# A change to a kernel

A Trainium2 kernel in raw Bass. Each change is traced through the code before it is run; then its result is given, and at the end why.

## The inputs

From the reference program:

~~~python
D_MODEL = 1024
BATCH = 1
SEQ = 512
DEPTH = 1
DEC_BATCH = 1
DEC_SEQ = 64
PAST_LEN = 512
CHUNK = 64
EPS = 1e-6
MIX_W = D_MODEL
SSD_W = MIX_W // 2
S5_W = MIX_W - SSD_W
SSD_HEAD_DIM = 64
SSD_HEADS = SSD_W // SSD_HEAD_DIM
SSD_GROUPS = 2
SSD_STATE = 128
CONV_K = 4
CONV_CH = SSD_W + 2 * SSD_GROUPS * SSD_STATE
S5_GROUP_CH = 16
S5_GROUPS = S5_W // S5_GROUP_CH
S5_STATE = 64
N_PROJ = SSD_W + CONV_CH + SSD_HEADS + S5_W
MEM_LEN = 256
X_HEADS = 4
X_HEAD_DIM = D_MODEL // X_HEADS
N_EXPERT_GROUPS = 4
EXPERTS_PER_GROUP = 8
N_EXPERTS = N_EXPERT_GROUPS * EXPERTS_PER_GROUP
TOP_K_INNER = 2
EXPERT_FF = 256
kernel_name = "hymba_ssd_s5_memxattn_hmoe_stream_step"
~~~

The reference program's inputs, by name, type and shape:

~~~text
x_prompt: float32 [1, 512, 1024]
x_sample: float32 [1, 64, 1024]
cache_conv: float32 [1, 1, 3, 1024]
state_ssd: float32 [1, 1, 8, 64, 128]
state_s5_re: float32 [1, 1, 32, 64]
state_s5_im: float32 [1, 1, 32, 64]
cache_mem_k: float32 [1, 1, 256, 4, 256]
cache_mem_v: float32 [1, 1, 256, 4, 256]
mem_prompt: float32 [1, 256, 1024]
norm_mix: float32 [1, 1024]
w_in: float32 [1, 1024, 2056]
conv_w: float32 [1, 4, 1024]
conv_b: float32 [1, 1024]
dt_bias: float32 [1, 8]
a_log: float32 [1, 8]
d_skip: float32 [1, 8]
ssd_norm: float32 [1, 512]
s5_a_re: float32 [1, 32, 64]
s5_a_im: float32 [1, 32, 64]
s5_log_dt: float32 [1, 32]
s5_b_re: float32 [1, 32, 64, 16]
s5_b_im: float32 [1, 32, 64, 16]
s5_c_re: float32 [1, 32, 16, 64]
s5_c_im: float32 [1, 32, 16, 64]
s5_d: float32 [1, 32, 16]
s5_w_glu: float32 [1, 512, 512]
w_out: float32 [1, 1024, 1024]
norm_x: float32 [1, 1024]
norm_mem: float32 [1, 1024]
w_q: float32 [1, 1024, 1024]
w_k: float32 [1, 1024, 1024]
w_v: float32 [1, 1024, 1024]
w_o: float32 [1, 1024, 1024]
norm_ffn: float32 [1, 1024]
w_router_group: float32 [1, 1024, 4]
b_router_group: float32 [1, 4]
w_router_expert: float32 [1, 1024, 4, 8]
b_router_expert: float32 [1, 4, 8]
w_gate: float32 [1, 32, 1024, 256]
w_up: float32 [1, 32, 1024, 256]
w_down: float32 [1, 32, 256, 1024]
norm_final: float32 [1024]
~~~

## The kernel

This version passes the check below. Parts that the changes do not touch are left out, as marked.

~~~python
from contextlib import ExitStack
import concourse.bass as bass
from concourse import mybir
ALU = mybir.AluOpType
ACT = mybir.ActivationFunctionType
AX = mybir.AxisListType
F32 = mybir.dt.float32
I32 = mybir.dt.int32
U32 = mybir.dt.uint32
P = 128
D = 1024
KD = D // P
NP, NS = 512, 64
T = NP + NS
TOK = [(0, 128), (128, 128), (256, 128), (384, 128), (512, 64)]
NT = len(TOK)
HALF = T // 2
EPS = 1e-6
SSD_W, S5_W = 512, 512
HEADS, HD, NST = 8, 64, 128
CONV_K, CONV_CH = 4, 1024
N_PROJ = 2056
COL_Z, COL_XBC, COL_DT, COL_U = 0, 512, 1536, 1544
GRP, GC, SN = 32, 16, 64
Q8 = 8
NJ = T // Q8
PAIRS = GRP // 2
SUP = NJ // 8
MEM, XH, XD = 256, 4, 256
NG, EG, NE, FF = 4, 8, 32, 256
CW = 256
# ... lines 32 to 36 left out
CAP = 80
# ... lines 38 to 42 left out
ROUTE_PARTS = ((0, T // 2), (T // 2, 4 * P), (4 * P, T))
# ... lines 44 to 58 left out
def plan_psum():
    plan = []
    def add(stage, who, *index):
        plan.append((stage, index, who))
# ... lines 63 to 70 left out
    for ri in range(2):
        add("cT", "act", ri)
    add("u", "act", 1, 0)
    for t in (3, 4):
        for h in range(2):
            add("xT", "act", t, h)
    for m in range(2, 4):
# ... lines 78 to 104 stand in the diff
                add("y", "act", i, g2)
        if i >= 1:
            for h in range(2):
# ... lines 108 to 190 left out
def build(nc, a, o):
    plan = plan_psum()
    job, rank, count = {}, {}, {"act": 0, "dve": 0}
    for j, (stage, index, who) in enumerate(plan):
# ... lines 195 to 201 left out
    with ExitStack() as ctx:
        def sb(name, shape, dt=F32):
            return ctx.enter_context(nc.sbuf_tensor(name, shape, dt))
        def sem(name):
            return ctx.enter_context(nc.semaphore(name))
# ... lines 207 to 214 left out
        reg_u = sb("region_u", [P, 5120])
        rows = sb("row_stage", [P, 3, D])
        ident = sb("ident", [P, P])
# ... lines 218 to 222 left out
        w_dt = sb("w_dt", [P, KD, HEADS])
# ... lines 224 to 231 left out
        dti = sb("s5_d_ident", [32, PAIRS * GC])
# ... lines 233 to 238 left out
        supr = sb("lam8_pow_re", [P, 8, PAIRS])
        supi = sb("lam8_pow_im", [P, 8, PAIRS])
        l8a = sb("lam8_same", [P, 2 * PAIRS])
        l8b = sb("lam8_cross", [P, 2 * PAIRS])
        s5p = sb("s5_params", [P, 5, PAIRS])
        s5s = sb("s5_scratch", [P, 20, PAIRS])
        s5f = sb("s5_final", [P, 4, PAIRS])
# ... lines 246 to 250 left out
        xT = act_a[:, :].rearrange("p (k t) -> p k t", k=KD)
        mix = act_b[:, :].rearrange("p (k t) -> p k t", k=KD)
        uT = mix[:, 4:8, :]
        xbc = conv[:, :].rearrange("p (k t) -> p k t", k=8)
        def view(reg, off, *shape):
            n = 1
            for s in shape:
                n *= s
            v = reg[:, off:off + n]
            if len(shape) == 2:
                return v.rearrange("p (a b) -> p a b", a=shape[0])
            if len(shape) == 3:
                return v.rearrange("p (a b c) -> p a b c", a=shape[0], b=shape[1])
            if len(shape) == 4:
                return v.rearrange("p (a b c d) -> p a b c d", a=shape[0], b=shape[1], c=shape[2])
            return v
        c_rows = view(reg_t, 0, 2, 4, 2, SN)
# ... lines 268 to 275 left out
        c_t = view(conv, 3328, 3, PAIRS, GC)
        bb = view(conv, 4096, 2, PAIRS, GC)
        R = view(reg_r, 0, 2, PAIRS, 8, GC)
# ... lines 279 to 285 stand in the diff
        sig = view(reg_u, 2048, 4, T)
        SS = view(reg_r, 0, 2 * PAIRS, NJ + 1)
        SSc = SS[:, :, 1:NJ + 1].rearrange("p a (s i) -> p a s i", i=8)
        h1 = view(reg_r, 2336, 2 * PAIRS, SUP)
        h2 = view(reg_r, 2624, 2 * PAIRS, SUP)
        h3 = view(reg_r, 2912, 2 * PAIRS, SUP)
        dtT = rows[0:HEADS, 0, 0:T]
        cv = [reg_u[:, 4352:4352 + CONV_OUT], rows[:, 2, 0:CONV_OUT]]
        s5row = view(reg_u, 4352, 4, P)
        conv_rows = view(reg_g, 0, 2, CONV_CH)
        ssd_buf = [reg_r, act_a]
        XDT = [view(r, 0, HEADS, HD) for r in ssd_buf]
        XDE = [view(r, 512, HEADS, HD) for r in ssd_buf]
        DU = [view(r, 1024, HEADS, P) for r in ssd_buf]
        MM = [view(r, 2048, HEADS, P) for r in ssd_buf]
# ... lines 301 to 319 left out
        xgT = [view(reg_t, 640 * i, KD, CAP) for i in range(2)]
# ... lines 321 to 337 left out
        ind, before = [rt(NT + 1, NE) for _ in range(2)]
# ... lines 339 to 355 left out
        banks = [ctx.enter_context(nc.psum_tensor(f"bank{i}", [P, 512], F32)) for i in range(8)]
        filled = sem("psum_filled")
        emptied = {"act": sem("emptied_by_act"), "dve": sem("emptied_by_dve")}
# ... lines 359 to 362 left out
        s5_loaded, vec_loaded, small_loaded = sem("s5_loaded"), sem("vec_loaded"), sem("small_loaded")
        gain_loaded = [sem("gain_loaded0"), sem("gain_loaded1")]
# ... lines 365 to 370 left out
        lam_ready, bb_ready, R_ready, G_ready, Gpool = [sem(n) for n in
            ("lam_ready", "bb_ready", "R_ready", "G_ready", "G_copied")]
        bd_ready, h_ready = sem("bd_ready"), sem("s5_states_ready")
        tap_ready, T_zero, T_ready = sem("tap_ready"), sem("T_zeroed"), sem("T_loaded")
# ... lines 375 to 408 left out
        def wait_filled(eng, *key):
            eng.wait_ge(filled, job[key] + 1)
            return bank_of(*key)
        def wait_emptied(eng, *key):
            who, n = rank[job[key]]
            eng.wait_ge(emptied[who], n)
# ... lines 415 to 432 stand in the diff
            return ring[:, c % SLOTS, :, :]
        def wait_chunk(eng, c):
            eng.wait_ge(ring_loaded[c % SLOTS], 16 * (c // SLOTS + 1))
        x_rows = [a["x_prompt"][0, t0:t0 + n, :] if t < 4 else a["x_sample"][0, :, :] for t, (t0, n) in enumerate(TOK)]
# ... lines 437 to 456 left out
        def wait_expert_chunk(eng, part, qq, s):
            eng.wait_ge(WSEM[s][part], 16 * qq + 16 * (WDENSE[3 * s + part] + 1))
# ... lines 459 to 467 left out
        def _(sp):
            def load_rows(n):
                sp.dma_start(rows[0:staged[n][1], ROW_SLOT[n], :], staged[n][0]).then_inc(row_loaded[ROW_SLOT[n]], 16)
            def load_chunk(c):
                if c >= SLOTS:
                    wait_filled(sp, *chunk_end[c - SLOTS])
                dst = slot(c).rearrange("p (k c) n -> p k (c n)", c=2) if c == CH_GLU else slot(c)
                sp.dma_start(dst, chunks[c]).then_inc(ring_loaded[c % SLOTS], 16)
            def load_gain(g, name):
                src = a[name] if name == "norm_final" else a[name].rearrange("o d -> (o d)")
                sp.dma_start(gain[:, g, :], src.partition_broadcast(P)).then_inc(gain_loaded[g], 16)
# ... lines 479 to 482 left out
            sp.dma_start(vec_rows[0:4, :], a["conv_w"].rearrange("o k c -> (o k) c")).then_inc(vec_loaded, 16)
            sp.dma_start(vec_rows[4:5, :], a["conv_b"]).then_inc(vec_loaded, 16)
            for copy in range(2):
# ... lines 486 to 491 stand in the diff
            load_chunk(1)
            sp.dma_start(w_dt[:, :, :], dram("w_in", "o (k p) n -> p (o k) n", p=P)[:, :, COL_DT:COL_DT + HEADS])\
                .then_inc(wdt_loaded, 16)
# ... lines 495 to 508 left out
            sp.wait_ge(tap_ready, 1)
            sp.wait_ge(T_zero, 1)
            for k in range(8):
                s = 7 - k
                for g2 in range(2):
                    sp.dma_start(Tm[GC * k:GC * (k + 1), g2::2, GC * s:P],
                                 tap[GC * g2:GC * (g2 + 1), :, 0:P - GC * s]).then_inc(T_ready, 16)
            for c in range(CH_GLU, CH_GLU + SLOTS):
                if c == CH_GLU + 4:
                    sp.wait_ge(h_ready, 1)
# ... lines 519 to 547 left out
            def load_part(qq, i, s, part):
                if isinstance(qq, int) and qq == 0:
                    wait_filled(sp, *WFREE[3 * s + part])
# ... lines 551 to 556 left out
                sp.dma_start(WSET[s][part], experts_of[part][bass.ds(SETS * i + s, 1), :, :]
                             .rearrange("e p n -> p (e n)")).then_inc(WSEM[s][part], 16)
# ... lines 559 to 575 left out
            for t, (t0, L) in enumerate(TOK):
# ... lines 577 to 582 left out
                dst = o["y_prompt"][0, t0:t0 + L, :] if t < 4 else o["y_sample"][0, :, :]
                sp.dma_start(dst, src).then_inc(y_stored[t % 3], 16)
# ... lines 585 to 589 left out
        def _(pool):
            n = [0]
            def step(ins):
                n[0] += 1
                return ins.then_inc(pstep, 1)
            def sync():
                pool.wait_ge(pstep, n[0])
# ... lines 597 to 620 left out
            def over_k(v):
                return v.unsqueeze(2).to_broadcast([P, PAIRS, 9, GC])
            for part, (c1, p1, c2, p2) in enumerate(((0, powr, 2, powi), (1, powi, 2, powr))):
                g = G[:, part].rearrange("p q (k c) -> p q k c", k=9)
                step(pool.tensor_tensor(g, over_k(c_t[:, c1]), over_c(p1), ALU.mult))
                step(pool.tensor_tensor(pa, over_k(c_t[:, c2]), over_c(p2), ALU.mult))
                sync()
# ... lines 628 to 641 stand in the diff
                    wait_filled(pool, "glu", 3, 1)
                    pool.wait_ge(da_ready, 1)
                if c >= 2:
                    wait_filled(pool, "seg", c - 2, 1)
                pool.tensor_tensor(DU[b][0:L, :, 0:L], da_v[0:L, c, :].unsqueeze(2).to_broadcast([L, HEADS, L]),
                                   tri_le[0:L, 0:L].unsqueeze(1).to_broadcast([L, HEADS, L]), ALU.mult)\
# ... lines 648 to 650 left out
                pool.tensor_tensor(xsd[b][:, :, 0:L], xbc[:, 0:4, XC[c]:XC[c] + L],
                                   dsk[:, :].unsqueeze(2).to_broadcast([P, 4, L]), ALU.mult).then_inc(xsd_ready, 1)
# ... lines 653 to 661 left out
            pool.iota(iot[:, CAP + NT:], [[-1, EG]], base=EG, channel_multiplier=0).then_inc(iota_ready, 1)
            wait_filled(pool, "pv", 2 * NT - 1)
            for b in range(2):
                pool.memset(xg[b][0:CAP], 0.0).then_inc(xg_zero, 1)
# ... lines 666 to 668 left out
            def gather(pp, i, b, reused=True):
# ... lines 670 to 672 left out
                pool.tensor_copy(cur_x[0:CAP, b:b + 1], idx_x[0:CAP, bass.ds(2 * i + b, 1)]).then_inc(gx_copied, 1)
                pool.wait_ge(gx_copied, 2 * pp + (b + 1))
                pool.sem_inc(waits_done, 1)
                pool.indirect_dma_start(
                    out=xg[b][0:CAP], out_offset=None, in_=xf_dram[:, :],
                    in_offset=bass.IndirectOffsetOnAxis(ap=cur_x[0:CAP, b:b + 1], axis=0),
                    bounds_check=T - 1, oob_is_err=False).then_inc(gathered[b], 16)
            def scatter(pp, i, b, reused=True):
# ... lines 681 to 683 left out
                pool.tensor_copy(cur_y[0:CAP, b:b + 1], idx_y[0:CAP, bass.ds(2 * i + b, 1)]).then_inc(gy_copied, 1)
# ... lines 685 to 688 left out
                pool.indirect_dma_start(
                    out=y2_dram[:, :], out_offset=bass.IndirectOffsetOnAxis(ap=cur_y[0:CAP, b:b + 1], axis=0),
                    in_=yo[b][0:CAP], in_offset=None,
                    bounds_check=2 * T - 1, oob_is_err=False).then_inc(scattered[b], 16)
# ... lines 693 to 714 left out
            pool.wait_ge(gain_loaded[0], 48)
# ... lines 716 to 720 left out
        def _(pe):
            def claim(*key):
                j = job[key]
                if j >= 8:
                    who, m = rank[j - 8]
                    pe.wait_ge(emptied[who], m)
                return banks[j % 8]
            def turn(out, in_):
                m = in_.shape[0]
                return pe.transpose(out, in_, ident[0:m, 0:m])
            def turn_rows(stage, t, first, L):
                for h in range(2):
                    ps = claim(stage, t, h)
                    if h == 0:
                        pe.wait_ge(normed, first + t + 1)
                    for k in range(4):
                        kk = 4 * h + k
                        s = ROW_SLOT[first + t] if first < NORM_H else t % 3
                        m = turn(ps[:, P * k:P * k + L], rows[0:L, s, P * kk:P * (kk + 1)])
# ... lines 740 to 756 left out
            def project_half(stage, c, mt, h, x):
                ps = claim(stage, mt, h)
                for k in range(KD):
                    m = pe.matmul(ps[:, 0:HALF], slot(c)[:, k, P * (mt % 2):P * (mt % 2 + 1)],
                                  x[:, k, HALF * h:HALF * (h + 1)], start=(k == 0), stop=(k == KD - 1))
                m.then_inc(filled, 1)
            def project(stage, first_chunk, m0, m1, x):
                for mt in range(m0, m1):
                    c = first_chunk + mt // 2
# ... lines 766 to 774 stand in the diff
                    wait_chunk(pe, CH_U + mt // 2)
                    project_half("u", CH_U + mt // 2, mt, h, xT)
            project_u(0, 0, 1)
            for ri in range(2):
                ps = claim("cT", ri)
                pe.wait_ge(s5_loaded, 16 * S5_LOADS)
                for i in range(4):
                    m = turn(ps[:, P * i:P * (i + 1)], c_rows[:, ri, i].rearrange("p a n -> p (a n)"))
                m.then_inc(filled, 1)
            project_u(0, 1, 2)
            turn_rows("xT", 3, NORM_X, P)
# ... lines 786 to 791 stand in the diff
                    pe.wait_ge(R_ready, 1)
                for i in range(4):
# ... lines 794 to 813 stand in the diff
                wait_emptied(pe, "ug", b // 2, b % 2)
                for qq in range(2):
                    q = 2 * b + qq
                    for ri in range(2):
                        for g2 in range(2):
                            off = (2 * qq + ri) * NJ
# ... lines 820 to 823 left out
            for b in range(4):
                ps = claim("tap", b)
                if b == 0:
                    pe.wait_ge(G_ready, 1)
                    pe.wait_ge(bd_ready, 4)
                for i in range(4):
                    q = 4 * b + i
                    for ri in range(2):
                        m = pe.matmul(ps[0:32, P * i:P * (i + 1)], bd[:, ri, q, :], G[:, ri, q, 0:P],
# ... lines 833 to 853 stand in the diff
                    pe.wait_ge(h_ready, 1)
                    pe.wait_ge(T_ready, 16 * 16)
                for g2 in range(2):
                    for qq in range(4):
                        g = 2 * (4 * i + qq) + g2
                        pe.matmul(ps[g2][0:NJ, P * qq:P * (qq + 1)], U[:, g, :], Tm[:, g, :],
                                  start=(qq == 0), stop=False, skip_group_check=True)
                for qq in range(4):
                    q = 4 * i + qq
                    for ri in range(2):
                        for g2 in range(2):
                            half = slice(SN * g2, SN * (g2 + 1))
# ... lines 866 to 882 left out
            wait_chunk(pe, CH_GLU)
# ... lines 884 to 908 left out
            def prep(c):
                t0, L = TOK[c]
# ... lines 911 to 942 left out
            def memory(stage, first_chunk, c):
                wait_chunk(pe, first_chunk + c)
# ... lines 945 to 1006 left out
            def turn_k(stage, k_rows):
                for b in range(4):
                    ps = claim(stage, b)
                    for i in range(2):
                        for t in range(2):
                            kk = 2 * b + i
                            off = MEM * i + P * t
                            m = turn(ps[:, off:off + P], k_rows[:, t, P * kk:P * (kk + 1)])
                    m.then_inc(filled, 1)
            memory("k_mem", CH_KV + 4, 3)
            wait_emptied(pe, "k_mem", 3, 1)
# ... lines 1018 to 1023 stand in the diff
                        c = first_chunk + 2 * h + cc
                        if t == 0:
                            wait_chunk(pe, c)
                        for k in range(KD):
                            m = pe.matmul(ps[0:L, CW * cc:CW * (cc + 1)], x[:, k, t0:t0 + L], slot(c)[:, k, :],
# ... lines 1029 to 1037 left out
            wait_chunk(pe, CH_Q)
# ... lines 1039 to 1042 left out
            for m, h in Q_FIRST:
                if h == 0:
                    wait_chunk(pe, CH_Q + m // 2)
# ... lines 1046 to 1089 left out
            for n in range(2 * NT + 1):
# ... lines 1091 to 1095 left out
                for m, h in Q_FILL.get(n, ()):
                    wait_chunk(pe, CH_Q + m // 2)
# ... lines 1098 to 1102 left out
            def route_part(i, last_tile):
                t0, t1 = ROUTE_PARTS[i]
# ... lines 1105 to 1115 left out
            for i, tiles in enumerate(((0, 1), (2, 3), (4,))):
                wait_emptied(pe, "routef", i)
                for t in tiles:
                    t0, L = TOK[t]
# ... lines 1120 to 1126 left out
            for who in ("act", "dve"):
                pe.wait_ge(emptied[who], count[who])
# ... lines 1129 to 1134 left out
            def expert(qq, s, last=False, reused=True):
# ... lines 1136 to 1140 left out
                if reused:
                    pe.wait_ge(hid_ready, 2 * pp + b)
                for part, (w, done) in enumerate(((gate, gate_done), (up, gu_done))):
# ... lines 1144 to 1151 stand in the diff
                pe.wait_ge(hid_ready, 2 * pp + (b + 1))
                wait_expert_chunk(pe, 2, qq, s)
                if reused:
# ... lines 1155 to 1182 left out
        def _(act):
# ... lines 1184 to 1190 left out
            def copy_out(dst, src, *key, scale=1.0, func=ACT.Copy):
                act.activation(dst, src, func, scale=scale).then_inc(emptied["act"], 1)
            def rstd(n):
                L = norm_len(n)
                act.wait_ge(ms_ready, n + 1)
                act.activation(stat[0:L, n, 16:17], stat[0:L, n, 15:16], ACT.Sqrt).then_inc(rstd_ready, 1)
            def turned(stage, t, dst, t0, L):
                for h in range(2):
                    ps = wait_filled(act, stage, t, h)
                    copy_out(dst[:, 4 * h:4 * h + 4, t0:t0 + L], ps[:, :].rearrange("p (k l) -> p k l", k=4)[:, :, 0:L])
            asks = [0]
            def small(out, in_, func, scale=1.0, last=True):
# ... lines 1203 to 1226 stand in the diff
                    half = slice(SN * g2, SN * (g2 + 1))
                    src = ps[half, :].rearrange("p (q g c) -> p q g c", g=2, c=GC)[:, :, g2, :]
                    if ri == 0:
                        act.activation(c_t[half, 0], src, ACT.Copy)
                        m = act.activation(c_t[half, 1], src, ACT.Copy, scale=-1.0)
                    else:
                        m = act.activation(c_t[half, 2], src, ACT.Copy, scale=-1.0)
                m.then_inc(emptied["act"], 1)
# ... lines 1235 to 1242 left out
            act.activation(s5s[:, 8, :], s5s[:, 7, :], ACT.Sin)
            small(s5s[:, 9, :], s5s[:, 7, :], ACT.Sin, scale=0.5)
            for mt in range(2, 4):
# ... lines 1246 to 1271 stand in the diff
            small(dtt[:, 1, :], dtt[:, 0, :], ACT.Exp, scale=-1.0)
            act.wait_ge(small_ask, 5)
            small(dtt[:, 4, :], dtt[:, 3, :], ACT.Ln)
            act.wait_ge(G_ready, 1)
# ... lines 1276 to 1281 left out
            for i in range(8):
                ps = wait_filled(act, "xbc", i, 0)
                copy_out(xbc[:, i, 3:3 + HALF], ps[:, 0:HALF])
                ps = wait_filled(act, "xbc", i, 1)
# ... lines 1286 to 1291 left out
                wait_emptied(act, "xbc", i, 1)
                if i >= 2:
                    act.wait_ge(conv_done, i - 1)
                act.activation(cv[i % 2], xbc[:, i, 0:CONV_OUT], ACT.Identity, scale=vecT[:, i, 0:1],
                               bias=vecT[:, i, 4:5]).then_inc(conv_first, 1)
            conv_silu(6)
# ... lines 1298 to 1306 stand in the diff
                    copy_out(Yj[0:NJ, i % 2].rearrange("p s (q g c) -> p q g s c", g=2, c=GC)[:, :, g2],
                             ps[0:NJ, :].rearrange("p (q s c) -> p q s c", q=4, c=GC), func=ACT.Gelu_apprx_tanh)
            for mt in range(4):
                for h in range(2):
                    ps = wait_filled(act, "glu", mt, h)
# ... lines 1312 to 1347 left out
            def copy_memory(stage, dst, c):
                for t in range(2):
                    ps = wait_filled(act, stage, c, t)
                    copy_out(dst[:, t, CW * c:CW * (c + 1)], ps[:, 0:CW])
            def store_memory(stage, src, name):
                wait_emptied(act, stage, 3, 1)
# ... lines 1354 to 1358 left out
            for c, (t0, L) in enumerate(TOK):
# ... lines 1360 to 1364 left out
                act.activation(sq[:, :, t0:t0 + L], mix[:, 0:4, t0:t0 + L], ACT.Square).then_inc(squared, 1)
# ... lines 1366 to 1393 left out
            def copy_q(mt, h):
                ps = wait_filled(act, "q", mt, h)
# ... lines 1396 to 1400 left out
            def probs(n):
# ... lines 1402 to 1409 left out
                m.then_inc(emptied["act"], 1)
            def o_tile(t):
                t0, L = TOK[t]
                rstd(NORM_F + t)
                act.wait_ge(normed, NORM_F + t + 1)
                act.dma_start(xf_dram[t0:t0 + L, :], rows[0:L, t % 3, :]).then_inc(f_stored[t % 3], 16)
# ... lines 1416 to 1433 left out
            def copy_route(i):
                t0, t1 = ROUTE_PARTS[i]
# ... lines 1436 to 1448 left out
            def act_expert(pp, b, last=False, reused=True):
# ... lines 1450 to 1457 left out
                act.activation(yo[b][0:CAP, 0:512], banks[4 + 2 * b][0:CAP, :], ACT.Copy).then_inc(yo_act, 1)
# ... lines 1459 to 1485 left out
        def _(dve):
            n = [0]
            def step(ins):
                n[0] += 1
                return ins.then_inc(dstep, 1)
            def sync():
                dve.wait_ge(dstep, n[0])
            def link(ins):
                step(ins)
                sync()
            def tt(out, x, y, op=ALU.mult):
                return dve.tensor_tensor(out, x, y, op)
            def copy_out(dst, src):
                dve.tensor_copy(dst, src).then_inc(emptied["dve"], 1)
# ... lines 1500 to 1508 left out
            def scale_rows(k, out, x, g, L):
                dve.wait_ge(rstd_ready, k + 1)
                dve.scalar_tensor_tensor(out, x, stat[0:L, k, 16:17], gain[0:L, g, :], ALU.mult, ALU.mult)\
                    .then_inc(normed, 1)
            def row_stats(k):
                dve.wait_ge(row_loaded[ROW_SLOT[k]], 16 * ROW_TURN[k])
                stats(k, rows[0:staged[k][1], ROW_SLOT[k], :], staged[k][1])
# ... lines 1516 to 1524 stand in the diff
            ps = wait_filled(dve, "s5par")
            step(dve.tensor_copy(s5d[:, :], ps[0:2 * GC, 80:96]))
# ... lines 1527 to 1536 stand in the diff
            step(tt(s[:, 2, :], aim, s[:, 0, :]))
            tt(s[:, 1, :], are, s[:, 0, :]).then_inc(small_ask, 1)
            sync()
            link(dve.tensor_scalar(s[:, 4, :], s[:, 2, :], 1.0 / TWO_PI, MAGIC, ALU.mult, ALU.add))
            link(dve.tensor_scalar(s[:, 5, :], s[:, 4, :], MAGIC, None, ALU.subtract))
# ... lines 1542 to 1574 left out
            dve.tensor_copy(supi[:, 0, :], powi[:, 8, :]).then_inc(lam_ready, 1)
# ... lines 1576 to 1587 left out
            dve.wait_ge(s5_loaded, 16 * S5_LOADS)
# ... lines 1589 to 1606 left out
            for ri in range(2):
                for g2 in range(2):
                    half = slice(SN * g2, SN * (g2 + 1))
                    dve.tensor_copy(bd[half, ri, :, GC * g2:GC * (g2 + 1)], bb[half, ri]).then_inc(bd_ready, 1)
# ... lines 1611 to 1632 left out
            for i in range(4):
                for h in range(2):
                    ps = wait_filled(dve, "ug", i, h)
# ... lines 1636 to 1645 left out
            def lam8_step(dst, src, m):
                def wide(v, lo, hi):
                    return v[:, lo:hi].unsqueeze(2).to_broadcast([P, hi - lo, m])
                step(tt(h1[:, :, 0:m], src, wide(l8a, 0, 2 * PAIRS)))
                step(tt(h2[:, 0:PAIRS, 0:m], src[:, PAIRS:, :], wide(l8b, 0, PAIRS)))
                step(tt(h2[:, PAIRS:, 0:m], src[:, 0:PAIRS, :], wide(l8b, PAIRS, 2 * PAIRS)))
# ... lines 1652 to 1660 stand in the diff
            for par in range(2):
                half = slice(HD * par, HD * (par + 1))
                step(dve.tensor_copy(dsk[half, :], dsk_rows[half, par::2]))
# ... lines 1664 to 1667 left out
            tt(raw[0:NS, 4, :], ps[0:NS, 32:40], dt_b[0:NS, :], ALU.add).then_inc(emptied["dve"], 1)
            sync()
            wait_emptied(dve, "dt")
            dve.scalar_tensor_tensor(d[:, 0, :], d[:, 5, :], -1.0, d[:, 5, :], ALU.mult, ALU.max).then_inc(small_ask, 1)
            dve.wait_ge(small_done, 4)
            link(dve.tensor_scalar(d[:, 3, :], d[:, 1, :], 1.0, None, ALU.add))
            dve.tensor_scalar(d[:, 6, :], d[:, 3, :], 1.0, None, ALU.subtract).then_inc(small_ask, 1)
# ... lines 1675 to 1683 left out
            link(tt(d[:, 0, :], d[:, 0, :], d[:, 1, :]))
            link(tt(dvf, dvf, d[:, 0, :], ALU.add))
            link(dve.scalar_tensor_tensor(dvf, d[:, 5, :], 0.0, dvf, ALU.max, ALU.add))
# ... lines 1687 to 1720 stand in the diff
                    ins = dve.scalar_tensor_tensor(cv[i % 2], xbc[:, i, k:k + CONV_OUT], vecT[:, i, k:k + 1], cv[i % 2],
                                                   ALU.mult, ALU.add)
# ... lines 1723 to 1726 left out
            dve.wait_ge(gain_loaded[1], 16)
# ... lines 1728 to 1736 left out
            wait_emptied(dve, "glu", 3, 1)
# ... lines 1738 to 1743 left out
            def prep(c):
                (t0, L), b = TOK[c], c % 2
                ps = wait_filled(dve, "cb", c)
                dve.tensor_tensor(CB[b][0:L, :, 0:L], ps[0:L, 0:2 * L].rearrange("p (g l) -> p g l", g=2),
                                  tri_le[0:L, 0:L].unsqueeze(1).to_broadcast([L, 2, L]), ALU.mult)\
                    .then_inc(emptied["dve"], 1)
# ... lines 1750 to 1753 left out
                dve.tensor_tensor(XDT[b][0:L], ps[0:L, :].rearrange("p (h d) -> p h d", h=HEADS),
                                  dt_v[0:L, c, :].unsqueeze(2).to_broadcast([L, HEADS, HD]), ALU.mult)\
                    .then_inc(emptied["dve"], 1)
# ... lines 1757 to 1762 left out
            for c, (t0, L) in enumerate(TOK):
# ... lines 1764 to 1769 left out
                tt(ac, ps[:, 0:4 * L].rearrange("p (i l) -> p i l", i=4), EC[b][:, :, 0:L]).then_inc(emptied["dve"], 1)
                ps = wait_filled(dve, "ydiag", c)
                wait_emptied(dve, "yoff", c)
                tt(ac, ps[:, 0:4 * L].rearrange("p (i l) -> p i l", i=4), ac, ALU.add).then_inc(emptied["dve"], 1)
                dve.wait_ge(xsd_ready, c + 1)
# ... lines 1775 to 1782 stand in the diff
                if c >= 1:
                    wait_emptied(dve, "state", c - 1)
                link(tt(st8, st8, expo[:, b, HEADS:].unsqueeze(2).to_broadcast([P, HEADS, HD])))
                ps = wait_filled(dve, "state", c)
                tt(st, st, ps[:, :], ALU.add).then_inc(emptied["dve"], 1)
# ... lines 1788 to 1790 left out
            dve.tensor_copy(sstat[0:NS, 0, 4:5], ps[0:NS, 4:5]).then_inc(emptied["dve"], 1)
# ... lines 1792 to 1795 left out
            for half in range(2):
                ps = wait_filled(dve, "rbc", half)
# ... lines 1798 to 1801 left out
                ins.then_inc(emptied["dve"], 1)
            wait_emptied(dve, "rbc", 1)
            dve.tensor_copy(sstat[:, 1, :], sstat[:, 2, :]).then_inc(mix_done, 1)
            def residual(stage, first, turned, g, t):
                L = TOK[t][1]
# ... lines 1807 to 1813 stand in the diff
                    wait_filled(dve, turned, t - 3, 1)
                    if first == NORM_F:
                        dve.wait_ge(f_stored[t % 3], 16)
                scale_rows(first + t, rows[0:L, t % 3, :], H[0:L, t, :], g, L)
            dve.wait_ge(h_loaded, 16 * NT)
            dve.wait_ge(gain_loaded[0], 32)
# ... lines 1820 to 1822 left out
            dve.wait_ge(gain_loaded[1], 32)
# ... lines 1824 to 1856 left out
            biased(ps, NS, 4, NT).then_inc(emptied["dve"], 1)
# ... lines 1858 to 1874 left out
            tt(r_d, r_m2, r_m1, ALU.subtract).then_inc(route_ask, 1)
# ... lines 1876 to 1896 left out
            dve.tensor_scalar(flag[:, :], r_max, float(CAP), None, ALU.is_gt).then_inc(emptied["dve"], 1)
# ... lines 1898 to 1902 left out
            def dve_expert(pp, b, last=False, reused=True):
                dve.wait_ge(silu_done, 2 * pp + (b + 1))
                dve.wait_ge(gu_done, 2 * pp + (b + 1))
                tt(hid[b].rearrange("p j l -> p (j l)"), gact[b].rearrange("p j l -> p (j l)"),
                   banks[3][:, 0:2 * CAP]).then_inc(hid_ready, 1)
# ... lines 1908 to 1912 left out
                dve.tensor_copy(yo[b][0:CAP, 512:D], banks[5 + 2 * b][0:CAP, :]).then_inc(yo_dve, 1)
# ... lines 1914 to 1954 left out
            def final_rows(t):
                L, k = TOK[t][1], NORM_Y + t
                dve.wait_ge(rstd_ready, k + 1)
                dve.scalar_tensor_tensor(y2[t][0:L, 1, :], H[0:L, t, :], stat[0:L, k, 16:17], gain[0:L, 0, :],
                                         ALU.mult, ALU.mult).then_inc(y_normed, 1)
            dve.wait_ge(gain_loaded[0], 48)
            for t in range(NT + 1):
                if t < NT:
                    L = TOK[t][1]
                    dve.wait_ge(y2_loaded[t], 16)
                    dve.scalar_tensor_tensor(H[0:L, t, :], y2[t][0:L, 0, :], gates[0:L, 0, t:t + 1], H[0:L, t, :],
                                             ALU.mult, ALU.add).then_inc(y2_added, 1)
                    dve.wait_ge(y2_added, t + 1)
                    dve.scalar_tensor_tensor(H[0:L, t, :], y2[t][0:L, 1, :], gates[0:L, 1, t:t + 1], H[0:L, t, :],
                                             ALU.mult, ALU.add).then_inc(h_final, 1)
# ... lines 1970 to 1991 left out
~~~

## The check

Each version is built for the chip and then run in the instruction-level simulator with its race detector on. The run must end, and the outputs must be finite and agree with the reference within bounds. A version can fail by a data race, a semaphore race, a deadlock, NaN or inf, wrong values, a read of memory that it has not written, or a refusal by the build. The simulator fills memory that was never written with NaN and refuses most reads of bytes that still belong to an earlier tile.

## Change 1, to the kernel above

~~~diff
--- before.py
+++ after.py
@@ -78,27 +78,27 @@
         add("u", "act", m, 0)
     for m in range(4):
         add("u", "act", m, 1)
+    for m in range(4):
+        for h in range(2):
+            add("z", "act", m, h)
     for b in range(8):
         add("wT", "dve" if b % 2 else "act", b)
-    for i in range(4):
-        for h in range(2):
-            add("uj", "act", i, h)
-        add("z", "act", i // 2, i % 2)
-        for h in range(2):
-            add("ug", "dve", i, h)
+    for i in range(5):
+        if i < 4:
+            for h in range(2):
+                add("uj", "act", i, h)
+        if i >= 1:
+            for h in range(2):
+                add("ug", "dve", i - 1, h)
     for b in range(8):
         add("v", "dve", b)
     for b in range(4):
         add("tap", "act", b)
-    add("dtf", "act", 0)
-    add("dtf", "act", 1)
+    add("dtf", "act")
     add("dt", "dve")
     for m in range(8):
         for h in range(2):
             add("xbc", "act", m, h)
-    for m in range(2, 4):
-        for h in range(2):
-            add("z", "act", m, h)
     for i in range(5):
         if i < 4:
             for g2 in range(2):
@@ -279,7 +279,7 @@
         G = view(reg_g, 0, 2, PAIRS, 9 * GC)
         WT = view(reg_t, 0, PAIRS, 2, P)
         Tm = view(reg_t, 0, GRP, P)
-        Uj = view(reg_u, 0, 2, 8, P)
+        Uj = rows[:, 0:2, :].rearrange("p b (g n) -> p b g n", g=8)
         U = view(reg_u, 2048, GRP, NJ)
         tap = view(reg_u, 0, PAIRS, P)
         Yj = view(reg_u, 0, 2, 8, P)
@@ -415,18 +415,18 @@
         chunks = []
         for c in range(2):
             chunks.append(dram("w_in", "o (k p) n -> p (o k) n", p=P)[:, :, COL_U + CW * c:COL_U + CW * (c + 1)])
-        for col in [COL_Z] + [COL_XBC + CW * c for c in range(4)] + [COL_Z + CW]:
+        for col in [COL_Z, COL_Z + CW] + [COL_XBC + CW * c for c in range(4)]:
             chunks.append(dram("w_in", "o (k p) n -> p (o k) n", p=P)[:, :, col:col + CW])
         chunks.append(dram("s5_w_glu", "o (k p) (c n) -> p (o k) c n", p=P, n=CW))
         for name in ("w_v", "w_k", "w_out", "w_q", "w_o"):
             for c in range(4):
                 chunks.append(dram(name, "o (k p) n -> p (o k) n", p=P)[:, :, CW * c:CW * (c + 1)])
-        chunk_end = ([("u", 2 * c + 1, 1) for c in range(2)] + [("z", 1, 1)]
-                     + [("xbc", 2 * c + 1, 1) for c in range(4)] + [("z", 3, 1), ("glu", 3, 1)]
+        chunk_end = ([("u", 2 * c + 1, 1) for c in range(2)] + [("z", 2 * c + 1, 1) for c in range(2)]
+                     + [("xbc", 2 * c + 1, 1) for c in range(4)] + [("glu", 3, 1)]
                      + [(w, c, 1) for w in ("v_mem", "k_mem") for c in range(4)]
                      + [("out", NT - 1, c // 2) for c in range(4)] + [("q", 2 * c + 1, 1) for c in range(4)]
                      + [("o", NT - 1, c // 2) for c in range(4)])
-        CH_U, CH_Z, CH_XBC, CH_GLU, CH_KV, CH_OUT, CH_Q, CH_O = 0, (2, 7), 3, 8, 9, 17, 21, 25
+        CH_U, CH_Z, CH_XBC, CH_GLU, CH_KV, CH_OUT, CH_Q, CH_O = 0, 2, 4, 8, 9, 17, 21, 25
         NCH = len(chunks)
         assert NCH == CH_O + 4
         def slot(c):
@@ -486,6 +486,10 @@
                 sp.dma_start(vec_rows[5:6, SSD_W * copy:SSD_W * (copy + 1)], a["ssd_norm"]).then_inc(vec_loaded, 16)
             sp.dma_start(vec_rows[6:9, :], a["cache_conv"].rearrange("o b k c -> (o b k) c")).then_inc(vec_loaded, 16)
             load_chunk(0)
+            for ri, name in enumerate(("s5_c_re", "s5_c_im")):
+                for copy in range(2):
+                    sp.dma_start(c_rows[:, ri, :, copy, :], a[name].rearrange("o g c n -> (o g c) n")
+                                 .rearrange("(i r) n -> r i n", r=P)).then_inc(s5_loaded, 16)
             for n in (3, 4):
                 wait_filled(sp, "xT", n - 3, 1)
                 load_rows(n)
@@ -628,14 +632,14 @@
                 step(pool.tensor_tensor(g, g, pa, ALU.add))
                 sync()
             pool.tensor_copy(s5s[:, 19, :], s5p[:, 3, :]).then_inc(G_ready, 1)
+            wait_filled(pool, "v", 7)
+            pool.memset(Tm, 0.0).then_inc(T_zero, 1)
             wait_filled(pool, "tap", 3)
             pool.wait_ge(R_ready, 1)
             step(pool.memset(xbc[:, :, 0:3], 0.0))
             wait_emptied(pool, "vec")
             sync()
             pool.tensor_copy(xbc[:, :, NP + 3:NP + 6], vecT[:, :, 6:9]).then_inc(conv_pad, 1)
-            wait_filled(pool, "v", 7)
-            pool.memset(Tm, 0.0).then_inc(T_zero, 1)
             for c, (t0, L) in enumerate(TOK):
                 b = c % 2
                 if c == 0:
@@ -766,9 +770,6 @@
                     wait_chunk(pe, c)
                     for h in range(2):
                         project_half(stage, c, mt, h, x)
-            def project_z(mt, h):
-                wait_chunk(pe, CH_Z[mt // 2])
-                project_half("z", CH_Z[mt // 2], mt, h, xT)
             def project_u(h, m0, m1):
                 wait_emptied(pe, "xT", 2 + 2 * h, 1)
                 for mt in range(m0, m1):
@@ -786,6 +787,7 @@
             turn_rows("xT", 4, NORM_X, NS)
             project_u(0, 2, 4)
             project_u(1, 0, 4)
+            project("z", CH_Z, 0, 4, xT)
             for b in range(8):
                 ps = claim("wT", b)
                 if b == 0:
@@ -794,20 +796,25 @@
                     q, ri = 2 * b + i // 2, i % 2
                     m = turn(ps[:, P * i:P * (i + 1)], R[:, ri, q].rearrange("p k c -> p (k c)"))
                 m.then_inc(filled, 1)
-            for i in range(4):
+            def u_blocks(i):
                 for h in range(2):
                     ps = claim("uj", i, h)
                     wait_emptied(pe, "u", i, 1)
                     for k in range(4 * h, 4 * h + 4):
                         m = turn(ps[0:NJ, P * (k % 4):P * (k % 4 + 1)], uT[:, i, 7 - k::Q8])
                     m.then_inc(filled, 1)
-                project_z(i // 2, i % 2)
+            def u_turned(i):
                 for h in range(2):
                     ps = claim("ug", i, h)
                     wait_emptied(pe, "uj", i, 1)
                     for g in range(4 * h, 4 * h + 4):
                         m = turn(ps[:, NJ * (g % 4):NJ * (g % 4 + 1)], Uj[0:NJ, i % 2, g, :])
                     m.then_inc(filled, 1)
+            u_blocks(0)
+            for i in range(4):
+                if i < 3:
+                    u_blocks(i + 1)
+                u_turned(i)
             for b in range(8):
                 ps = claim("v", b)
                 wait_emptied(pe, "wT", b)
@@ -833,21 +840,23 @@
                                       start=(ri == 0), stop=(ri == 1))
                 m.then_inc(filled, 1)
             pe.wait_ge(wdt_loaded, 16)
-            for h in range(2):
-                ps = claim("dtf", h)
-                for k in range(KD):
-                    m = pe.matmul(ps[0:HEADS, 0:HALF], w_dt[:, k, :], xT[:, k, HALF * h:HALF * (h + 1)],
-                                  start=(k == 0), stop=(k == KD - 1))
-                m.then_inc(filled, 1)
+            ps = claim("dtf")
+            def dt_part(t, k):
+                (t0, L), p0, c0 = TOK[t], 32 * (t % 4), P * (t // 4)
+                return pe.matmul(ps[p0:p0 + HEADS, c0:c0 + L], w_dt[:, k, :], xT[:, k, t0:t0 + L],
+                                 start=(k == 0), stop=(k == KD - 1))
+            for k in range(KD):
+                for t in range(4):
+                    dt_part(t, k)
+            for k in range(KD):
+                m = dt_part(4, k)
+            m.then_inc(filled, 1)
             ps = claim("dt")
-            wait_emptied(pe, "dtf", 1)
+            wait_emptied(pe, "dtf")
             for t, (t0, L) in enumerate(TOK):
                 m = turn(ps[0:L, 8 * t:8 * t + 8], dtT[:, t0:t0 + L])
             m.then_inc(filled, 1)
             project("xbc", CH_XBC, 0, 8, xT)
-            for mt in range(2, 4):
-                for h in range(2):
-                    project_z(mt, h)
             def y_blocks(i):
                 ps = [claim("y", i, g2) for g2 in range(2)]
                 if i == 0:
@@ -1018,6 +1027,17 @@
             turn_k("kT", k_tok)
             def token_tile(stage, first_chunk, x, t):
                 t0, L = TOK[t]
+                if L == NS:
+                    ps = [claim(stage, t, h) for h in range(2)]
+                    for cc in range(2):
+                        for k in range(KD):
+                            for h in range(2):
+                                m = pe.matmul(ps[h][NS * h:NS * (h + 1), CW * cc:CW * (cc + 1)], x[:, k, t0:t0 + L],
+                                              slot(first_chunk + 2 * h + cc)[:, k, :],
+                                              start=(k == 0), stop=(k == KD - 1))
+                                if cc == 1 and k == KD - 1:
+                                    m.then_inc(filled, 1)
+                    return
                 for h in range(2):
                     ps = claim(stage, t, h)
                     for cc in range(2):
@@ -1144,8 +1164,10 @@
                     wait_expert_chunk(pe, part, qq, s)
                     for j in range(2):
                         for k in range(KD):
-                            m = pe.matmul(banks[2 + part][:, CAP * j:CAP * (j + 1)], w[:, k, j::2], xgT[b][:, k, :],
-                                          start=(k == 0), stop=(k == KD - 1))
+                            for half in range(2):
+                                cols = slice(HD * half, HD * (half + 1))
+                                m = pe.matmul(banks[2 + part][cols, CAP * j:CAP * (j + 1)], w[:, k, j::2][:, cols],
+                                              xgT[b][:, k, :], start=(k == 0), stop=(k == KD - 1))
                     m.then_inc(done, 1)
                 if not last:
                     turn_x(pp + b, 1 - b)
@@ -1203,24 +1225,20 @@
                 if last:
                     asks[0] += 1
                 act.activation(out, in_, func, scale=scale).then_inc(small_done, 1)
-            rstd(0)
             for ri, name in enumerate(("s5_b_re", "s5_b_im")):
                 act.dma_start(b_raw[:, ri], a[name].rearrange("o (q g) n c -> (o g n) q c", g=2)).then_inc(s5_loaded, 16)
-            for ri, name in enumerate(("s5_c_re", "s5_c_im")):
-                for copy in range(2):
-                    act.dma_start(c_rows[:, ri, :, copy, :], a[name].rearrange("o g c n -> (o g c) n")
-                                  .rearrange("(i r) n -> r i n", r=P)).then_inc(s5_loaded, 16)
+            rstd(0)
             rstd(1)
             turned("xT", 0, xT, *TOK[0])
             rstd(2)
             turned("xT", 1, xT, *TOK[1])
+            rstd(3)
             def copy_u(mt, h):
                 ps = wait_filled(act, "u", mt, h)
                 copy_out(uT[:, mt, HALF * h:HALF * (h + 1)], ps[:, 0:HALF])
             turned("xT", 2, xT, *TOK[2])
-            rstd(3)
+            rstd(4)
             copy_u(0, 0)
-            rstd(4)
             for ri in range(2):
                 ps = wait_filled(act, "cT", ri)
                 for g2 in range(2):
@@ -1246,26 +1264,27 @@
                 copy_u(mt, 0)
             for mt in range(4):
                 copy_u(mt, 1)
+            act.wait_ge(G_ready, 1)
+            for mt in range(4):
+                for h in range(2):
+                    ps = wait_filled(act, "z", mt, h)
+                    copy_out(mix[:, mt, HALF * h:HALF * (h + 1)], ps[:, 0:HALF], func=ACT.Silu)
             for b in range(0, 8, 2):
                 ps = wait_filled(act, "wT", b)
                 copy_out(WT[:, 2 * b:2 * b + 2].rearrange("p q r n -> p (q r n)"), ps[:, :])
-            def copy_z(mt, h):
-                ps = wait_filled(act, "z", mt, h)
-                copy_out(mix[:, mt, HALF * h:HALF * (h + 1)], ps[:, 0:HALF], func=ACT.Silu)
             for i in range(4):
                 for h in range(2):
                     ps = wait_filled(act, "uj", i, h)
                     copy_out(Uj[0:NJ, i % 2].rearrange("p g (k c) -> p k g c", c=GC)[:, 4 * h:4 * h + 4],
                              ps[0:NJ, :].rearrange("p (k g c) -> p k g c", k=4, c=GC))
-                if i == 0:
-                    act.wait_ge(G_ready, 1)
-                copy_z(i // 2, i % 2)
             for b in range(4):
                 ps = wait_filled(act, "tap", b)
                 copy_out(tap[0:32, 4 * b:4 * b + 4, :].rearrange("p k c -> p (k c)"), ps[0:32, :])
-            for h in range(2):
-                ps = wait_filled(act, "dtf", h)
-                copy_out(dtT[:, HALF * h:HALF * (h + 1)], ps[0:HEADS, 0:HALF])
+            ps = wait_filled(act, "dtf")
+            for t, (t0, L) in enumerate(TOK):
+                p0, c0 = 32 * (t % 4), P * (t // 4)
+                m = act.activation(dtT[:, t0:t0 + L], ps[p0:p0 + HEADS, c0:c0 + L], ACT.Copy)
+            m.then_inc(emptied["act"], 1)
             act.wait_ge(small_loaded, 16 * SMALL_LOADS)
             act.wait_ge(small_ask, 4)
             act.activation(dtt[:, 2, 0:HEADS], a_lg[:, :], ACT.Exp)
@@ -1298,9 +1317,6 @@
             conv_silu(7)
             rstd(5)
             rstd(6)
-            for mt in range(2, 4):
-                for h in range(2):
-                    copy_z(mt, h)
             for i in range(4):
                 for g2 in range(2):
                     ps = wait_filled(act, "y", i, g2)
@@ -1516,9 +1532,14 @@
             def row_scale(k, g):
                 x = rows[0:staged[k][1], ROW_SLOT[k], :]
                 scale_rows(k, x, x, g, staged[k][1])
-            dve.wait_ge(gain_loaded[0], 16)
             for k in range(3):
                 row_stats(k)
+                if k == 0:
+                    dve.wait_ge(gain_loaded[0], 16)
+                row_scale(k, 0)
+            for k in range(3, NT):
+                row_stats(k)
+            for k in range(3, NT):
                 row_scale(k, 0)
             ps = wait_filled(dve, "vec")
             copy_out(vecT[:, :, :].rearrange("p k v -> p (k v)"), ps[:, 0:72])
@@ -1527,10 +1548,6 @@
             copy_out(s5p[:, :, :].rearrange("p k v -> p (k v)"), ps[:, 0:80])
             wait_emptied(dve, "s5par")
             dve.tensor_copy(s5s[:, 18, :], s5p[:, 2, :]).then_inc(small_ask, 1)
-            for k in range(3, NT):
-                row_stats(k)
-            for k in range(3, NT):
-                row_scale(k, 0)
             s = s5s
             are, aim = s5p[:, 0, :], s5p[:, 1, :]
             dve.wait_ge(small_done, 1)
@@ -1652,9 +1669,40 @@
                 sync()
                 link(tt(h3[:, :, 0:m], h1[:, :, 0:m], h2[:, :, 0:m], ALU.add))
                 link(tt(dst, dst, h3[:, :, 0:m], ALU.add))
-            wait_emptied(dve, "tap", 3)
-            tap0 = tap[0:32, :, 0:GC]
-            tt(tap0, tap0, dti[:, :].rearrange("p (q c) -> p q c", q=PAIRS), ALU.add).then_inc(tap_ready, 1)
+            def add_skip():
+                wait_emptied(dve, "tap", 3)
+                tap0 = tap[0:32, :, 0:GC]
+                tt(tap0, tap0, dti[:, :].rearrange("p (q c) -> p q c", q=PAIRS), ALU.add).then_inc(tap_ready, 1)
+            for i in range(1, 8):
+                if i == 4:
+                    add_skip()
+                lam8_step(SSc[:, :, :, i], SSc[:, :, :, i - 1], SUP)
+            step(dve.tensor_copy(l8a[:, 0:PAIRS], supr[:, 7, :]))
+            step(dve.tensor_copy(l8a[:, PAIRS:], supr[:, 7, :]))
+            step(dve.tensor_scalar(l8b[:, 0:PAIRS], supi[:, 7, :], -1.0, None, ALU.mult))
+            step(dve.tensor_copy(l8b[:, PAIRS:], supi[:, 7, :]))
+            sync()
+            for c in range(1, SUP - 1):
+                lam8_step(SSc[:, :, c, 7:8], SSc[:, :, c - 1, 7:8], 1)
+            f1 = rows[:, 0, 0:16 * 49].rearrange("p (q s i) -> p q s i", q=PAIRS, s=7)
+            f2 = rows[:, 1, 0:16 * 49].rearrange("p (q s i) -> p q s i", q=PAIRS, s=7)
+            wait_filled(dve, "dt")
+            def pw(v):
+                return v[:, 0:7, :].rearrange("p i q -> p q i").unsqueeze(2).to_broadcast([P, PAIRS, 7, 7])
+            def carry(r):
+                return SSc[:, PAIRS * r:PAIRS * (r + 1), 0:7, 7:8].to_broadcast([P, PAIRS, 7, 7])
+            for r in range(2):
+                dst = SSc[:, PAIRS * r:PAIRS * (r + 1), 1:8, 0:7]
+                step(tt(f1, pw(supr), carry(r)))
+                step(tt(f2, pw(supi), carry(1 - r)))
+                sync()
+                link(tt(dst, dst, f1, ALU.add))
+                link(tt(dst, dst, f2, ALU.subtract if r == 0 else ALU.add))
+            fin = s5f[:, :, :].rearrange("p (b r) q -> p b (r q)", b=2)
+            step(dve.tensor_copy(fin[:, 0, :], SS[:, :, 64]))
+            step(dve.tensor_copy(fin[:, 1, :], SS[:, :, 72]))
+            sync()
+            dve.tensor_copy(SS[:, :, 64], s5p[:, 3:5, :].rearrange("p r q -> p (r q)")).then_inc(h_ready, 1)
             d = dtt
             ps = wait_filled(dve, "dt")
             dve.wait_ge(small_loaded, 16 * SMALL_LOADS)
@@ -1687,34 +1735,6 @@
             dve.scalar_tensor_tensor(da_v[:, :, :], dt_v[:, :, :], -1.0,
                                      d[:, 2, 0:HEADS].unsqueeze(1).to_broadcast([P, NT, HEADS]), ALU.mult, ALU.mult)\
                 .then_inc(da_ready, 1)
-            for i in range(1, 8):
-                lam8_step(SSc[:, :, :, i], SSc[:, :, :, i - 1], SUP)
-            step(dve.tensor_copy(l8a[:, 0:PAIRS], supr[:, 7, :]))
-            step(dve.tensor_copy(l8a[:, PAIRS:], supr[:, 7, :]))
-            step(dve.tensor_scalar(l8b[:, 0:PAIRS], supi[:, 7, :], -1.0, None, ALU.mult))
-            step(dve.tensor_copy(l8b[:, PAIRS:], supi[:, 7, :]))
-            sync()
-            for c in range(1, SUP - 1):
-                lam8_step(SSc[:, :, c, 7:8], SSc[:, :, c - 1, 7:8], 1)
-            f1 = rows[:, 0, 0:16 * 49].rearrange("p (q s i) -> p q s i", q=PAIRS, s=7)
-            f2 = rows[:, 1, 0:16 * 49].rearrange("p (q s i) -> p q s i", q=PAIRS, s=7)
-            wait_filled(dve, "xT", 4, 1)
-            def pw(v):
-                return v[:, 0:7, :].rearrange("p i q -> p q i").unsqueeze(2).to_broadcast([P, PAIRS, 7, 7])
-            def carry(r):
-                return SSc[:, PAIRS * r:PAIRS * (r + 1), 0:7, 7:8].to_broadcast([P, PAIRS, 7, 7])
-            for r in range(2):
-                dst = SSc[:, PAIRS * r:PAIRS * (r + 1), 1:8, 0:7]
-                step(tt(f1, pw(supr), carry(r)))
-                step(tt(f2, pw(supi), carry(1 - r)))
-                sync()
-                link(tt(dst, dst, f1, ALU.add))
-                link(tt(dst, dst, f2, ALU.subtract if r == 0 else ALU.add))
-            fin = s5f[:, :, :].rearrange("p (b r) q -> p b (r q)", b=2)
-            step(dve.tensor_copy(fin[:, 0, :], SS[:, :, 64]))
-            step(dve.tensor_copy(fin[:, 1, :], SS[:, :, 72]))
-            sync()
-            dve.tensor_copy(SS[:, :, 64], s5p[:, 3:5, :].rearrange("p r q -> p (r q)")).then_inc(h_ready, 1)
             for i in range(8):
                 dve.wait_ge(conv_first, i + 1)
                 for k in range(1, CONV_K):
@@ -1775,8 +1795,6 @@
                 wait_emptied(dve, "ydiag", c)
                 link(tt(ac, ac, xsd[b][:, :, 0:L], ALU.add))
                 y = mix[:, 0:4, t0:t0 + L]
-                if c == 0:
-                    wait_emptied(dve, "z", 3, 1)
                 tt(y, y, ac).then_inc(y_gated, 1)
                 st8 = st.rearrange("p (h d) -> p h d", h=HEADS)
                 wait_emptied(dve, "tot", c)
@@ -1807,7 +1825,8 @@
                 for h in range(2):
                     ps = wait_filled(dve, stage, t, h)
                     x = H[0:L, t, 512 * h:512 * (h + 1)]
-                    tt(x, x, ps[0:L, :], ALU.add).then_inc(emptied["dve"], 1)
+                    p0 = NS * h if L == NS else 0
+                    tt(x, x, ps[p0:p0 + L, :], ALU.add).then_inc(emptied["dve"], 1)
                 wait_emptied(dve, stage, t, 1)
                 stats(first + t, H[0:L, t, :], L)
                 if t >= 3:
~~~

### Trace

1. Hunks in order.
- Plan: z moves ahead of wT; uj runs one ahead of ug; dtf becomes one job.
- `Uj` moves from `reg_u` to `rows` slots 0 and 1.
- Chunks: z becomes chunks 2 and 3, xbc 4 to 7, with `chunk_end` reordered.
- SP: takes the four `c_rows` loads on `s5_loaded`.
- Pool: the `Tm` memset moves before the tap wait.
- PE: z early; `u_blocks`/`u_turned`; `dt_part` in four quadrants; a split 64-row `token_tile`; expert gate/up split into 64-column halves.
- ACT: DMA and rstd order, G_ready before z, dtf copied in five pieces.
- DVE: rows 3 and 4 before vec; the S5 scan before dt; a z wait removed; residual reads partition 64.

2. Do claims match the plan? The plan gives uj0, uj1, ug0, uj2, ug1, uj3, ug2, ug3. PE runs `u_blocks(0)`, then `u_blocks(1)`, `u_turned(0)`, `u_blocks(2)`, `u_turned(1)`, `u_blocks(3)`, `u_turned(2)`, `u_turned(3)`: the same. ACT's order is z (8), even wT, uj, tap, dtf, xbc, which is its order in the plan. DVE keeps ug, v, dt. Ranks agree.

3. `Uj` has two buffers. Can ACT overwrite block 0 with block 2 while PE reads it? ACT waits for `filled` of uj(2,0), which PE issues after ug(0). The Trainium skill's page on TensorE says matmuls complete in program order, so ug(0) is done. Block 3 over block 1 follows the same way through ug(1).

4. Who else uses rows 0 and 1? The xT turns precede uj on PE. `dtT` is rows[0:8, 0, 0:576], written after dtf is filled, hence after ug(3). `f1` and `f2` (784 columns each) now wait for `wait_filled(dve, "dt")`. PE fills dt only after `wait_emptied(pe, "dtf")`, so both the `dtT` write and its read precede them. The former xT wait would not have covered this; the new one does. The memory-row load lines are left out.

5. Startup order: can rows 3 and 4 before vec cause a cycle? SP loads row 3 after xT(0,1) is filled, row 4 after xT(1,1). These need normed 1 and 2, supplied by `row_scale(0)` and `row_scale(1)`. ACT's rstd(3) needs ms_ready 4 and rstd(4) needs 5; DVE computes both statistics before scaling row 3. Neither waits for vec. ACT now performs rstd(4) before `copy_u(0, 0)`, so DVE reaches the vec copy. No cycle appears.

6. `s5_loaded`: still two b and four c DMAs among the loads, 16 each. The printed waits use the full `16 * S5_LOADS`, so the two issuing queues need no mutual order. `c_rows` has the same destination and is loaded before its turns.

7. z early: ACT waits for G_ready before z. The printed G chain on Pool needs c_t, filled from cT earlier on ACT. No printed part of it needs z or wT. Mix rows 2 and 3 are now written before tap; aliases of that storage are in left-out lines. The removed `wait_emptied(dve, "z", 3, 1)` is covered, since DVE waits for emptied glu(3,1), a higher ACT count.

8. Pool: `wait_filled(pool, "v", 7)` means every v matmul has read WT, so clearing reg_t is safe. Tap reads `bd` and `G`. The T loads still wait for both tap_ready and T_zero.

9. dt bank: t=0..3 write partitions 0-7, 32-39, 64-71, 96-103 at columns 0:128, with groups interleaved over k. Does one start clear another's bits? The Trainium skill's PSUM page gives a zero region of bank × 32-partition quadrant, so these four are independent. t=4 returns to quadrant 0, columns 128:192, after t=0 has finished; it clears bits, not data. ACT copies all five parts, 576 columns, and only the last raises emptied.

10. Bank claims near dt: with job dt = D, D-1 is dtf, D-5..D-2 tap and D-8 is v(5), emptied before the scan. DVE waits for tap(3) emptied at i=4 and later for dt filled. ACT reaches tap and dtf without a new DVE product beyond ug, v and earlier work. Its small_ask 4 wait comes after the dtf copy. PE may pause at D+8 until dt is emptied, but the scan does not need xbc. No cycle.

11. Scan placement: does `lam8_step(SSc[:, :, :, 1], SSc[:, :, :, 0], SUP)` read v copies that are not waited for? Formerly `wait_emptied(dve, "dt")`, whose DVE rank covers v, came between. Now no printed wait does so before the first step. VectorE read-after-write needs a semaphore. The end of the v block and the injection of the sample's initial state, which must already have been added to SS before the scan, lie in left-out lines. A wait there cannot be confirmed or denied. This remains a possible race rather than a shown one.

12. Scan internals: each step syncs before consuming h1/h2 and links its result. `l8a` and `l8b` are replaced after the last link and synced. `add_skip` writes only tap, and the final state copies are synced before h_ready. The later dt section does not read `f1` or `f2`.

13. `token_tile` for t=4: half 0 writes bank A partitions 0-63, half 1 bank B partitions 64-127. cc=1 starts after cc=0 ends in each bank, so finished data stay. Filled increments come h0 then h1, matching the jobs. Chunk pairs 0-1 and 2-3 end with those same increments. The earlier tiles already waited for all chunks.

14. Residual: `p0 = NS * h` gives 0 and 64, matching the writes. The inputs are one SBUF tensor at quadrant 0 and one PSUM tensor at quadrant 2; the stated VectorE hazard concerns two SBUF inputs in different quadrants, so this read is outside it.

15. Expert: `w[:, k, j::2]` has 128 columns; halves 0:64 and 64:128 land on the same partitions. The quadrant sets are disjoint, so each start is independent. j=1 uses columns 80:160 after j=0 has ended. The done increment rides the last half, and PE completes in order.

16. Ring: `CH_Z` 2 with mt//2 gives chunks 2 and 3, `CH_XBC` 4 gives 4 to 7, GLU stays 8; `chunk_end` has the same nine entries in that order. Consumption follows loading.

17. Weighing: the bank groups, rows aliases and bank ring close. The riskiest access is the first scan read of SS after the v copies. Its closing line is not printed, yet no printed line shows a failure, and the needed state injection makes a wait there plausible. For `f1` over `dtT`, `wait_filled(dve, "dt")` closes the hazard. A pass is the forecast, with a data race as the main alternative.

Verdict before the run: it passes the check (chance of passing: 70 in 100).

### Result

The version passed the check. It also gave the right result on a Trainium2 chip.

## Why change 1 passed

A near version failed with a data race:

~~~text
PsumBankConflict: PSUM bank conflict (core 0): PE WRITE(bank3) and the earlier PE WRITE(bank3) both use PSUM bank 3, partitions 0-31, and nothing orders them: the earlier instruction is PE instruction #423 and engine PE is only synchronized with PE instructions through #422. PSUM collision: two Tensor Engine matmuls from different row tiles (stationary operands at SBUF partitions 0 and 32, tiling mode 32x128) write the same PSUM bank quadrant (partitions 0-127 and 0-127) without ordering. The PE array runs different row tiles of one tiling mode concurrently; on trn2 this is NRT error 1004 (PSUM_COLLISION) at 4 or more fp32 columns per matmul and silently wrong sums at 1-2 columns.
[cut]
~~~

From that version to this one:

~~~diff
--- before.py
+++ after.py
@@ -290,6 +290,5 @@
         h2 = view(reg_r, 2624, 2 * PAIRS, SUP)
         h3 = view(reg_r, 2912, 2 * PAIRS, SUP)
-        dtT = [rows[32 * (t % 4):32 * (t % 4) + HEADS, 0, P * (t // 4):P * (t // 4) + L]
-               for t, (t0, L) in enumerate(TOK)]
+        dtT = rows[0:HEADS, 0, 0:T]
         cv = [reg_u[:, 4352:4352 + CONV_OUT], rows[:, 2, 0:CONV_OUT]]
         s5row = view(reg_u, 4352, 4, P)
@@ -731,7 +730,7 @@
                     pe.wait_ge(emptied[who], m)
                 return banks[j % 8]
-            def turn(out, in_, p0=0):
+            def turn(out, in_):
                 m = in_.shape[0]
-                return pe.transpose(out, in_, ident[p0:p0 + m, p0:p0 + m])
+                return pe.transpose(out, in_, ident[0:m, 0:m])
             def turn_rows(stage, t, first, L):
                 for h in range(2):
@@ -856,5 +855,5 @@
             wait_emptied(pe, "dtf")
             for t, (t0, L) in enumerate(TOK):
-                m = turn(ps[0:L, 8 * t:8 * t + 8], dtT[t], 32 * (t % 4))
+                m = turn(ps[0:L, 8 * t:8 * t + 8], dtT[:, t0:t0 + L])
             m.then_inc(filled, 1)
             project("xbc", CH_XBC, 0, 8, xT)
@@ -1285,5 +1284,5 @@
             for t, (t0, L) in enumerate(TOK):
                 p0, c0 = 32 * (t % 4), P * (t // 4)
-                m = act.activation(dtT[t], ps[p0:p0 + HEADS, c0:c0 + L], ACT.Copy)
+                m = act.activation(dtT[:, t0:t0 + L], ps[p0:p0 + HEADS, c0:c0 + L], ACT.Copy)
             m.then_inc(emptied["act"], 1)
             act.wait_ge(small_loaded, 16 * SMALL_LOADS)
@@ -1688,5 +1687,5 @@
             f1 = rows[:, 0, 0:16 * 49].rearrange("p (q s i) -> p q s i", q=PAIRS, s=7)
             f2 = rows[:, 1, 0:16 * 49].rearrange("p (q s i) -> p q s i", q=PAIRS, s=7)
-            wait_filled(dve, "xT", 4, 1)
+            wait_filled(dve, "dt")
             def pw(v):
                 return v[:, 0:7, :].rearrange("p i q -> p q i").unsqueeze(2).to_broadcast([P, PAIRS, 7, 7])
~~~

The fragile place is the set of five `"dt"` transposes, which all write one PSUM bank. The change computes dt in four output quadrants, at `p0 = 32 * (t % 4)`, so `ps` holds the pieces at partitions 0, 32, 64 and 96. ACT brings each back to `dtT[:, t0:t0 + L]`, where `dtT = rows[0:HEADS, 0, 0:T]`. Every `turn` input and its identity then start at partition 0, so all five use one row tile.

The near version left the pieces on their own partitions and passed `32 * (t % 4)` to `turn`. For t=0 and t=1 the inputs start at partitions 0 and 32, and both outputs cover partitions 0-127 of one bank. That matches the message: row tiles 0 and 32, mode 32x128, bank 3. The pair is likely these two transposes, since the message names no source line.

The rule is in the message and on the Trainium skill's PSUM page: different row tiles of one tiling mode must not write one bank × quadrant unordered, and queue order does not separate them. Both give error 1004 at 4 or more fp32 columns, silently wrong sums at 1-2.

The `dt_part` matmuls are safe otherwise: each contracts over all 128 partitions, and t=0 to 3 write different quadrants. t=4 returns to quadrant 0 after the t=0 group.

The trace in hindsight. The forecast was right. Step 9 examined the quadrant outputs of `dt_part` and step 4 the placement of `dtT`, but neither asked which row tile the five transposes use; that place, the one the near version broke, went untested. 

Steps 4, 7 and 11 rested in part on left-out lines: the memory-row loads, aliases of mix storage, and the end of the v block. The last supported only a "possible race", and the pass settles for the simulator that the scan's first read is ordered. The chip run gave the right result, but one right result does not prove every order safe.

To carry over. When small matmul outputs are moved to other partition quadrants and then transposed, check the start partition of each transpose's input: transposes from different row tiles of one tiling mode into one PSUM bank × quadrant, with nothing else ordering them, collide even in program order on TensorE.
